# A change to a kernel

A Trainium2 kernel in raw Bass. Each change is traced through the code before it is run; then its result is given, and at the end why.

## The inputs

From the reference program:

~~~python
D_MODEL = 1024
BATCH = 1
SEQ = 256
DEPTH = 2
DEC_BATCH = 8
DEC_SEQ = 8
PAST_LEN = 1024
PAGE_SIZE = 128
N_MIXERS = 2
N_GDN_LAYERS = (DEPTH + 1) // 2
N_NSA_LAYERS = DEPTH // 2
RMS_EPS = 1e-6
GDN_QK_HEADS = 8
GDN_V_HEADS = 16
GDN_DK = 128
GDN_DV = 128
GDN_QK_DIM = GDN_QK_HEADS * GDN_DK
GDN_V_DIM = GDN_V_HEADS * GDN_DV
GDN_CONV_CH = 2 * GDN_QK_DIM + GDN_V_DIM
GDN_CONV_W = 4
GDN_CHUNK = 64
GDN_PROJ = GDN_CONV_CH + GDN_V_DIM + 2 * GDN_V_HEADS
NSA_HEADS = 16
NSA_KV_GROUPS = 4
NSA_GROUP_SIZE = NSA_HEADS // NSA_KV_GROUPS
NSA_DH = 64
NSA_Q_DIM = NSA_HEADS * NSA_DH
NSA_KV_DIM = NSA_KV_GROUPS * NSA_DH
NSA_N_KV = 6
NSA_N_GATES = 3
NSA_PROJ = NSA_Q_DIM + NSA_N_KV * NSA_KV_DIM + NSA_N_GATES * NSA_HEADS
CMP_STRIDE = 16
CMP_LEN = 2 * CMP_STRIDE
CMP_HIDDEN = 256
SEL_BLOCK = 64
SEL_TOPN = 8
WINDOW = 512
NSA_Q_BLOCK = 64
NEG_INF = -1e30
FORCE_SCORE = 1e9
D_FF = 2816
FFN_CONV_W = 3
kernel_name = "hybrid_gdn_nsa_convffn_step"
~~~

The reference program's inputs, by name, type and shape:

~~~text
x_prompt: float32 [1, 256, 1024]
x_sample: float32 [8, 8, 1024]
cache_nsa_kv: float32 [1, 80, 128, 4, 4, 64]
cache_nsa_win: float32 [1, 8, 512, 2, 4, 64]
state_gdn_s: float32 [1, 8, 16, 128, 128]
state_gdn_conv: float32 [1, 8, 3, 4096]
state_ffn_conv: float32 [2, 8, 2, 2816]
page_table: int32 [8, 8]
gdn_norm: float32 [1, 1024]
gdn_w_in: float32 [1, 1024, 6176]
gdn_conv_w: float32 [1, 4, 4096]
gdn_a_log: float32 [1, 16]
gdn_dt_bias: float32 [1, 16]
gdn_out_norm: float32 [1, 128]
gdn_w_out: float32 [1, 2048, 1024]
nsa_norm: float32 [1, 1024]
nsa_w_in: float32 [1, 1024, 2608]
nsa_cmp_pe: float32 [1, 2, 32, 64]
nsa_cmp_w1: float32 [1, 2, 32, 64, 256]
nsa_cmp_w2: float32 [1, 2, 256, 64]
nsa_w_out: float32 [1, 1024, 1024]
ffn_norm: float32 [2, 1024]
ffn_w_up: float32 [2, 1024, 5632]
ffn_conv_w: float32 [2, 3, 2816]
ffn_w_down: float32 [2, 2816, 1024]
final_norm: float32 [1024]
~~~

## The kernel

This version passes the check below. Parts that the changes do not touch are left out, as marked.

~~~python
from contextlib import ExitStack
import numpy as np
import concourse.bass as bass
from concourse import mybir
ALU = mybir.AluOpType
ACT = mybir.ActivationFunctionType
F32 = mybir.dt.float32
F32R = mybir.dt.float32r
I32 = mybir.dt.int32
AX = mybir.AxisListType
P = 128
D = 1024
KD = D // P
TP, NB, TQ = 256, 8, 8
TS = NB * TQ
# ... lines 16 to 27 left out
HEADS, GROUPS, DH = 16, 4, 64
REP = HEADS // GROUPS
Q_DIM = HEADS * DH
KV_DIM = GROUPS * DH
NKV = 6
PAST, PAGE, NPOOL = 1024, 128, 80
NPG = PAST // PAGE
WIN = 512
STRIDE, CLEN, CHID = 16, 32, 256
NSUB = PAST // STRIDE
NCMP = NSUB - 1
PSUB = TP // STRIDE
PCMP = PSUB - 1
# ... lines 41 to 44 left out
MASKED = -1e30
RING = 4
SLOT = NFT * P
# ... lines 48 to 61 left out
def constants():
    parts, where, at = [], {}, 0
# ... lines 64 to 101 left out
    slopes = 2.0 ** (-8.0 * np.arange(1, HEADS + 1) / HEADS)
# ... lines 103 to 115 left out
    new = np.full((P, NB, TS), MASKED)
# ... lines 117 to 135 left out
        self.sem, self.order, self.at, self.first = sem, order, 0, len(order) if lag else 1 if loop else 0
        self.index = {name: n for n, name in enumerate(order)}
        assert len(self.index) == len(order)
    def step(self, name):
        assert self.order[self.at] == name, (name, self.order[self.at])
        self.at = (self.at + 1) % len(self.order)
        return 1
    def count(self, name, it=0):
        return it * len(self.order) + self.index[name] + 1 + self.first
    def all_before(self, it, extra=0):
# ... lines 146 to 164 left out
def build(nc, ins, outs, where, base_cols):
    ctx = ExitStack()
    with ctx:
        def sem(name):
            return ctx.enter_context(nc.semaphore(name))
        def steps(name, order, loop=False, lag=False):
            return Steps(sem(name), order, loop, lag)
# ... lines 172 to 176 left out
        psum = ctx.enter_context(nc.psum_tensor("psum", [P, 8, 512], F32))
# ... lines 178 to 185 left out
        def const(name, parts=P):
            at, n = where[name]
            return tables[0:parts, at:at + n]
        ident, ones = const("ident"), const("ones")
# ... lines 190 to 248 left out
        for tb, rows in ((0, P), (1, P), (2, TS)):
# ... lines 250 to 287 left out
            pe.matmul(psum[:, SUM_BANK, 0:T], ones, rinv, start=True, stop=True).then_inc(pe_steps.sem, pe_steps.step("sum"))
# ... lines 289 to 365 left out
        class NormAhead:
# ... lines 367 to 370 left out
                self.pe_steps = steps(f"{name}_summed", ["sum"])
# ... lines 372 to 381 left out
            def add(self, dve, k):
# ... lines 383 to 398 left out
                pe.matmul(psum[:, SUM_BANK, 0:T], ones, rinv, start=True, stop=True).then_inc(self.pe_steps.sem, self.pe_steps.step("sum"))
            def act_root(self, act):
                act.wait_ge(self.pe_steps.sem, self.pe_steps.count("sum"))
# ... lines 402 to 437 left out
        def stream(sp, name, source, only=None):
# ... lines 439 to 551 left out
        core = space.at
# ... lines 553 to 654 left out
        ea = space.take(1, parts=VH)
# ... lines 656 to 681 left out
            act.activation(ea, a_log, ACT.Exp).then_inc(act_steps.sem, act_steps.step("ea"))
# ... lines 683 to 706 left out
            dve.reciprocal(inv_qk, inv_qk).then_inc(dve_steps.sem, dve_steps.step("inv"))
            for j in range(8):
                normed(j)
            dve.wait_ge(act_steps.sem, act_steps.count("ea"))
# ... lines 711 to 750 left out
            pe.wait_ge(dve_steps.sem, dve_steps.count("inv"))
# ... lines 752 to 792 left out
        both = lambda names: [f"{x}{h}" for x in names for h in range(2)]
# ... lines 794 to 833 left out
        C = dict(
# ... lines 835 to 849 left out
        def sp_compress(sp):
# ... lines 851 to 879 left out
            new = outs["gdn_s_sample"].rearrange("l b h k v -> (l h) k b v")
# ... lines 881 to 915 left out
        def turn_rows(pe, u, m, first=False):
# ... lines 917 to 925 left out
            for j in range(4):
                c0 = (j % 2) * P
# ... lines 928 to 931 left out
        def hidden_part(pe, u, v, n, none_follows=None):
# ... lines 933 to 938 left out
            for t, half, part in HIGH_FIRST[3 * piece:3 * piece + 3]:
# ... lines 940 to 945 left out
                if part == "low_rows" and half == 1:
                    if t == 1:
                        done = C["pe"].step(f"u{m}")
# ... lines 949 to 955 left out
        def compressed_rows(pe, u, v, last_unit=False):
# ... lines 957 to 966 left out
            else:
                for g in range(GROUPS):
                    for t in range(2):
                        for b in range(2):
                            c0 = group_at(g) + b * NCMP
# ... lines 972 to 974 left out
        def copy_turned_rows(act, u, m, first=False, none_follow=()):
# ... lines 976 to 1129 left out
                pe.matmul(psum[:, B_BANK[h], P:2 * P], kS[:, P:2 * P], d["S"][:, 0, :], start=True, stop=True).then_inc(pe_steps.sem, pe_steps.step(f"ks1{h}"))
# ... lines 1131 to 1236 left out
        def rows_of(dve, i, h):
# ... lines 1238 to 1319 left out
                        dve.tensor_tensor(pair(hd[h]["P"][:, 0:n]), pair(psum[:, A_BANK[h], 0:n]),
                                          const(f"level{k}").unsqueeze(1).to_broadcast([P, 2, P]), ALU.mult).then_inc(dve_steps.sem, dve_steps.step(f"p{k}{h}"))
# ... lines 1322 to 1330 left out
                    dve.scalar_tensor_tensor(out=hd[h]["R"][0:TS, 2, :], in0=psum[0:TS, B_BANK[h], 3 * P:4 * P], scalar=col(TS, 2, C_N, i, h),
                                                    in1=hd[h]["R"][0:TS, 2, :], op0=ALU.mult, op1=ALU.add).then_inc(dve_steps.sem, dve_steps.step(f"rs{h}"))
# ... lines 1333 to 1339 left out
                    dve.tensor_copy(hd[h]["S"][:, 0, :], psum[:, B_BANK[h], 0:P]).then_inc(dve_steps.sem, dve_steps.step(f"s1{h}"))
                for h in range(2):
                    dve.wait_ge(pe_steps.sem, pe_steps.count(f"ks1{h}", i))
                    dve.scalar_tensor_tensor(out=hd[h]["R"][:, 1, :], in0=psum[:, B_BANK[h], P:2 * P], scalar=col(P, 1, C_N, i, h),
                                                    in1=hd[h]["R"][:, 1, :], op0=ALU.mult, op1=ALU.add).then_inc(dve_steps.sem, dve_steps.step(f"r1{h}"))
# ... lines 1345 to 1351 left out
                    dve.scalar_tensor_tensor(out=hd[h]["S"][:, 1, :], in0=hd[h]["S"][:, 0, :], scalar=hd[h]["egc"][:, TP - 1:TP],
                                                    in1=psum[:, B_BANK[h], 3 * P:4 * P], op0=ALU.mult, op1=ALU.add).then_inc(dve_steps.sem, dve_steps.step(f"s2{h}"))
# ... lines 1354 to 1465 left out
            dve.reciprocal(inv16, inv16).then_inc(dve_steps.sem, dve_steps.step("inv"))
# ... lines 1467 to 1639 left out
        def nsa_stages():
# ... lines 1641 to 1646 left out
            def table(name, *dims):
                at, n = where[name]
                ap = att[:, at - base_cols:at - base_cols + n]
                if dims:
                    ap = ap.rearrange("p (a b) -> p a b", a=dims[0])
                return ap
            w2 = space.take(4, DH)
            ckT_p = space.take(2, PCMP)
# ... lines 1655 to 1663 left out
            kvT = space.take(12, T)
            rows_s = space.take(NKV * KV_DIM, parts=TS)
            after_rows_s = space.at
            rows_p = space.take(2, NKV * KV_DIM)
# ... lines 1668 to 1677 left out
            K_SEL, V_SEL, K_WIN, V_WIN = (slice(x * KV_DIM, (x + 1) * KV_DIM) for x in (2, 3, 4, 5))
            def stream_in(sp):
                w0 = UNITS["nsa_in"][0]
                w = ins["nsa_w_in"][0].rearrange("(k p) n -> p k n", p=P)
                for n in range(10):
                    sp.wait_ge(unit_done, w0 + n - RING + 1)
                    sl = slot(w0 + n)[:, 0:KD * 256]
                    if n < 4:
                        c0 = (n // 2) * 512 + (n % 2) * P
                        views = [(sl.rearrange("p (k r h d) -> p k r h d", k=KD, r=2, h=2)[:, :, r, h, :],
                                  w[:, :, c0 + 256 * h + DH * r:c0 + 256 * h + DH * (r + 1)]) for h in range(2) for r in range(2)]
                    else:
                        c0 = Q_DIM + (n - 4) * 256
# ... lines 1691 to 1824 left out
            def act_rows(act):
                act_steps, pe_steps = R["act"], R["pe"]
                def silu_rows(kv, name):
                    act.wait_ge(pe_steps.sem, pe_steps.count(name))
                    for t in range(2):
                        last = act.activation(hid_p[:, kv, t * 60:(t + 1) * 60], psum[:, 6 + kv, CHID + t * 60:CHID + (t + 1) * 60], ACT.Silu,
                                              bias=pe_bias[:, 2 * kv + t:2 * kv + t + 1])
# ... lines 1832 to 1898 left out
            o_parts = space.take(2, 6, DH, off=ring_at + 2 * SLOT + 2 * Q_DIM)
            space.at = ring_at + 3 * SLOT
            qs, s0, s1, p1 = space.take(TP), space.take(2, 2, P), space.take(2, 2, TP), space.take(2, 4 * P)
            assert space.at <= cut
            space.at = idle_at + KD * T
            p0, sc_p, mx_p, sm_p, c_p = space.take(2, 2 * P), space.take(2, 2 * PCMP), space.take(2, 6), space.take(2, 6), space.take(2, 6)
# ... lines 1905 to 1911 left out
            pT = space.take(12, P, off=dead + 2 * PAST)
# ... lines 1913 to 1915 left out
            pc = space.take(2, 2 * P, off=xpg_at + 2 * WIN + 64, parts=PCMP)
            assert xpg_at + 2 * WIN + 64 + 4 * P <= xpg_at + 2 * (GP + TP + NB * (GP + TQ)) * 2 + 8 * 27
            space.at = work
            v_sel = space.take(NPG, KV_DIM)
# ... lines 1920 to 1923 left out
            sc = sc_wide[:, 0:NCMP]
            pcT = space.take(P, parts=NCMP)
# ... lines 1926 to 1931 left out
            pTn = space.take(2 * P, parts=TS)
            o_wide = space.take(P)
            o_s = o_wide[:, 0:DH]
            assert space.at <= size
# ... lines 1936 to 1946 stand in the diff
            FIRST_BANKS = (3, 0, 1, 2, 6, 7)
            v_in, k_out, v_out, zeroed = sem("sample_v_in"), sem("key_window_stored"), sem("value_window_stored"), sem("q2_zeroed")
            win_out = outs["win_sample"].rearrange("l b w c j d -> (l b) w (c j d)")
            LAST = NB - 1
            def stream_mixed(sp):
# ... lines 1952 to 1957 left out
                def store_window(it, c0, src, done):
                    dst = win_out[bass.ds(it, 1)].rearrange("o w c -> (o w) c")[:, c0:c0 + KV_DIM]
                    sp.dma_start(dst[0:P - TQ, :], src[TQ:P, 0, :]).then_inc(done, 16)
                    sp.dma_start(dst[P - TQ:WIN - TQ, :].rearrange("(t p) c -> p t c", p=P), src[:, 1:, :]).then_inc(done, 16)
                for n in range(2):
                    load_out(n)
                sp.sem_inc(k_out, 16)
                sp.sem_inc(v_out, 16)
                sp.wait_ge(stage_closed, 4 * 8)
                with sp.Fori(0, NB) as it:
                    sp.wait_ge(kw_in, 16 * (it + 1))
                    store_window(it, 0, k_win, k_out)
                    for g in range(NPG):
                        page = sp.value_load(pages_sb[0:1, bass.ds(NPG * it + NB * NPG + g, 1)], min_val=0, max_val=NPOOL - 1)
# ... lines 1972 to 1994 left out
            def pe_turn_keys(pe, n, it, first=False):
# ... lines 1996 to 1999 left out
                if not first:
                    pe.wait_ge(A["act"].sem, A["act"].count(f"t{n - 1}", it) if n else A["act"].count("t5", it - 1))
                b = FIRST_BANKS[n] if first else T_BANK_K
                for j in range(4):
                    src = k_sel[:, 4 * (n % 2) + j, :] if n < 4 else k_win[:, j, :]
                    gp = n // 2 if n < 4 else n - 4
                    last = pe.transpose(psum[:, b, j * P:(j + 1) * P], src[:, gp * P:(gp + 1) * P], ident)
                last.then_inc(A["pe"].sem, A["pe"].step(f"t{n}"))
            def act_turn_keys(act, n, it, first=False):
                act.wait_ge(A["pe"].sem, A["pe"].count(f"t{n}", it))
                dst = kT[:, n // 2, 512 * (n % 2):512 * (n % 2 + 1)] if n < 4 else kTw[:, n - 4, :]
                act.copy(dst, psum[:, FIRST_BANKS[n] if first else T_BANK_K, :]).then_inc(A["act"].sem, A["act"].step(f"t{n}"))
            def pe_compressed_scores(pe, it):
                for g in range(GROUPS):
                    lo = slice(64 * (g % 2), 64 * (g % 2) + DH)
                    last = pe.matmul(psum[32 * g:32 * g + 32, Y_BANK, 0:NCMP], q2[lo, g // 2, :], ck_now[lo, g // 2, :], start=True, stop=True)
                last.then_inc(A["pe"].sem, A["pe"].step("cmp"))
            def pe_turn_compressed(pe, it):
                pe.wait_ge(A["dve"].sem, A["dve"].count("pcmp", it))
                pe.transpose(psum[:, Z_BANK, 0:P], sc_wide, ident).then_inc(A["pe"].sem, A["pe"].step("pc"))
            def pe_importance(pe, it):
                pe.wait_ge(A["dve"].sem, A["dve"].count("pc", it))
                pe.matmul(psum[:, Z_BANK, P:P + FREE_BLKS], pcT, table("overlap")[0:NCMP, :], start=True, stop=True).then_inc(A["pe"].sem, A["pe"].step("ir"))
            def pe_importance_sum(pe, it):
# ... lines 2024 to 2030 stand in the diff
                pe_turn_keys(pe, 1, 0, first=True)
                pe_compressed_scores(pe, 0)
                pe_turn_keys(pe, 2, 0, first=True)
                pe_turn_compressed(pe, 0)
                pe_importance(pe, 0)
                pe_turn_keys(pe, 3, 0, first=True)
                pe_importance_sum(pe, 0)
# ... lines 2038 to 2052 stand in the diff
                    for g in range(GROUPS):
                        done = pe.matmul(psum[group_rows[g], bank_, c0:c0 + n], q2[rows_of[g % 2], g // 2, :], keys(rows_of[g % 2], g // 2), start=True, stop=True)
                    return done
                def sequence_outputs(c0, pieces):
                    for n, (p_of, v_of) in enumerate(pieces):
                        for g in range(GROUPS):
# ... lines 2059 to 2079 stand in the diff
                    pe_turn_keys(pe, 0, it)
                    pe.wait_ge(ds.sem, ds.count("ssn", i))
                    pe.wait_ge(A["act"].sem, A["act"].count("q", it))
                    pe_turn_keys(pe, 1, it)
                    pe_compressed_scores(pe, it)
                pe.wait_ge(as_.sem, as_.count("ewin", i))
# ... lines 2086 to 2092 stand in the diff
                    for x in range(2):
                        pe.transpose(b[:, x * P:(x + 1) * P], s0[:, h, x, :], ident)
                        done = pe.transpose(b[0:PCMP, (2 + x) * P:(3 + x) * P], sc_p[:, h, x * PCMP:(x + 1) * PCMP], ident)
                done.then_inc(ps.sem, ps.step("ta"))
                pe.wait_ge(as_.sem, as_.count("esel", i))
                pe.wait_ge(ds.sem, ds.count("oT1", i - 1))
                for j in range(8):
                    done = pe.transpose(psum[:, X_BANK[j // 4], (j % 4) * P:(j % 4 + 1) * P], ss[:, j * P:(j + 1) * P], ident)
                done.then_inc(ps.sem, ps.step("pts"))
                pe.transpose(psum[0:TS, Z_BANK, 0:P], ss[:, PAST:], ident)
                pe.transpose(psum[0:TS, Z_BANK, P:2 * P], sw[:, WIN:], ident).then_inc(ps.sem, ps.step("ptn"))
                pe.wait_ge(as_.sem, as_.count("pc", i))
                for h in range(2):
                    o = psum[:, P_BANK[h], 0:4 * DH].rearrange("p (b d) -> p b d", b=4)
                    for t in range(2):
                        pe.matmul(o[:, 3 * t, :], pc[:, h, t * P:(t + 1) * P], cv_p[:, (2 * gp + h) * DH:(2 * gp + h + 1) * DH], start=True, stop=True)
                    for x, vc in ((0, V_SEL), (1, V_WIN)):
                        done = pe.matmul(o[:, 1 + x, :], p0[:, h, x * P:(x + 1) * P], rows_p[:, 0, head_cols(vc, h)], start=True, stop=True)
# ... lines 2111 to 2123 stand in the diff
                sequence_outputs(0, [(lambda r: pcT[:, r], lambda c: cv_now[:, c])]).then_inc(ps.sem, ps.step("ocmp"))
# ... lines 2125 to 2139 stand in the diff
                pe.wait_ge(as_.sem, as_.count("p1", i))
# ... lines 2141 to 2147 stand in the diff
                    pe_importance_sum(pe, it)
                    pe_turn_keys(pe, 4, it)
                    pe_turn_keys(pe, 5, it)
                    pe.wait_ge(A["dve"].sem, A["dve"].count("is", it))
                pe.wait_ge(ds.sem, ds.count("red", i))
                pe.transpose(psum[:, Z_BANK, 0:P], o_wide, ident).then_inc(ps.sem, ps.step("ot"))
            def act_take_q(act, it):
                act.copy(ck_now, ckT[:, :, bass.ds(NCMP * it, NCMP)])
                done = act.copy(q2.rearrange("p a (r q) -> p (a r) q", r=4), qT[:, :, bass.ds(TP + TQ * it, TQ)])
                done.then_inc(A["act"].sem, A["act"].step("q"))
            def act_take_values(act, it):
                act.copy(cv_now, one(cv[:, bass.ds(it, 1), :])).then_inc(A["act"].sem, A["act"].step("cv"))
            def act_compressed(act, it):
# ... lines 2161 to 2167 stand in the diff
                act_take_q(act, 0)
                act_turn_keys(act, 0, 0, first=True)
                act_turn_keys(act, 1, 0, first=True)
                act_compressed(act, 0)
# ... lines 2172 to 2195 stand in the diff
                    act.wait_ge(ps.sem, ps.count("sel", i))
                    act_take_q(act, it)
                    act_turn_keys(act, 0, it)
                    act_turn_keys(act, 1, it)
                act.wait_ge(ps.sem, ps.count("ptw", i))
                act.copy(pT[:, 8:12, :], psum[:, X_BANK[2], :].rearrange("p (a b) -> p a b", a=4)).then_inc(as_.sem, as_.step("ptw"))
                act.wait_ge(ds.sem, ds.count("msel", i))
                act.activation(ss, ss, ACT.Exp, bias=mx[:, 1:2], accum_out=sm[:, 1:2]).then_inc(as_.sem, as_.step("esel"))
                act.wait_ge(ps.sem, ps.count("ta", i))
                act.copy(p0, psum[:, P_BANK[0]:P_BANK[1] + 1, 0:2 * P]).then_inc(as_.sem, as_.step("p0"))
                act.copy(pc, psum[0:PCMP, P_BANK[0]:P_BANK[1] + 1, 2 * P:4 * P]).then_inc(as_.sem, as_.step("pc"))
# ... lines 2207 to 2230 stand in the diff
                dve.wait_ge(A["pe"].sem, A["pe"].count("cmp", it))
                dve.tensor_tensor(sc, psum[:, Y_BANK, 0:NCMP], table("bias_cmp"), ALU.add).then_inc(a.sem, a.step("scmp"))
                dve.wait_ge(a.sem, a.count("scmp", it))
                dve.tensor_reduce(mx[:, 0:1], sc, AX.X, ALU.max, negate=True).then_inc(a.sem, a.step("mcmp"))
            def dve_compressed_scale(dve, it):
                a = A["dve"]
                dve.wait_ge(A["act"].sem, A["act"].count("ecmp", it))
                dve.reciprocal(sm[:, 0:1], sm[:, 0:1]).then_inc(a.sem, a.step("icmp"))
                dve.wait_ge(a.sem, a.count("icmp", it))
                dve.tensor_scalar(sc, sc, sm[:, 0:1], None, ALU.mult).then_inc(a.sem, a.step("pcmp"))
            def dve_take(dve, name, dst, src, it):
                dve.wait_ge(A["pe"].sem, A["pe"].count(name, it))
                dve.tensor_copy(dst, src).then_inc(A["dve"].sem, A["dve"].step(name))
            def dve_rank(dve, it):
                a = A["dve"]
                dve.wait_ge(a.sem, a.count("is", it))
                other = imp.unsqueeze(1).to_broadcast([P, n14, n14])
                this = imp.unsqueeze(2).to_broadcast([P, n14, n14])
# ... lines 2249 to 2251 left out
                dve.tensor_tensor(cmpe, cmpe, table("earlier", n14), ALU.mult).then_inc(a.sem, a.step("eqe"))
                dve.wait_ge(a.sem, a.count("eqe", it))
                dve.tensor_tensor(cmpg, cmpg, cmpe, ALU.add).then_inc(a.sem, a.step("gte"))
                dve.wait_ge(a.sem, a.count("gte", it))
                dve.tensor_reduce(rank, cmpg, AX.X, ALU.add).then_inc(a.sem, a.step("rank"))
# ... lines 2257 to 2263 stand in the diff
                dve_compressed_max(dve, 0)
                dve_compressed_scale(dve, 0)
                dve_take(dve, "pc", pcT, psum[0:NCMP, Z_BANK, 0:P], 0)
# ... lines 2267 to 2294 stand in the diff
                dve.tensor_tensor(sw[:, WIN:], psum[:, Y_BANK, 128:128 + TS], new, ALU.add).then_inc(ds.sem, ds.step("swn"))
                dve.wait_ge(ds.sem, ds.count("swn", i))
                dve.tensor_reduce(mx[:, 2:3], sw, AX.X, ALU.max, negate=True).then_inc(ds.sem, ds.step("mwin"))
# ... lines 2298 to 2311 stand in the diff
                if not last:
                    dve_compressed_max(dve, it)
                if not last:
                    dve_compressed_scale(dve, it)
                dve.wait_ge(ps.sem, ps.count("ptn", i))
# ... lines 2317 to 2330 stand in the diff
                dve.reciprocal(sm[:, 1:3], sm[:, 1:3]).then_inc(ds.sem, ds.step("inv"))
                dve.wait_ge(ds.sem, ds.count("inv", i))
                gate = one(gate_s[:, bass.ds(i, 1), :])
                dve.tensor_copy(cc[:, 0:1], gate[:, 0:1])
                dve.tensor_tensor(cc[:, 1:3], sm[:, 1:3], gate[:, 1:3], ALU.mult).then_inc(ds.sem, ds.step("c"))
                if not last:
                    dve.wait_ge(ps.sem, ps.count("ocmp", i))
                    dve_take(dve, "pc", pcT, psum[0:NCMP, Z_BANK, 0:P], it)
                dve.wait_ge(as_.sem, as_.count("eb", i))
                dve.reciprocal(sm_p[:, :, 4:6], sm_p[:, :, 4:6]).then_inc(ds.sem, ds.step("invb"))
                dve.wait_ge(ds.sem, ds.count("invb", i))
                dve.tensor_tensor(c_p[:, :, 4:6], sm_p[:, :, 4:6], gates[:, :, 4:6], ALU.mult).then_inc(ds.sem, ds.step("cb"))
                if not last:
                    dve_take(dve, "ir", imp_r, psum[:, Z_BANK, P:P + n14], it)
                dve.wait_ge(ps.sem, ps.count("o", i))
                dve.wait_ge(ds.sem, ds.count("c", i))
# ... lines 2347 to 2358 stand in the diff
                if not last:
                    dve_rank(dve, it)
                dve.wait_ge(ps.sem, ps.count("ot", i))
                ot = psum[0:DH, Z_BANK, 0:P].rearrange("p (t e q) -> p t e q", t=8, e=2)
                for e in range(2):
                    dve.tensor_copy(hT[64 * e:64 * e + DH, :, bass.ds(TP + TQ * i, TQ)], ot[:, :, e, :]).then_inc(ds.sem, ds.step(f"oT{e}"))
            out_blocks = [(tb, half) for tb in range(2) for half in range(2)]
            def pe_prompt_out(pe):
                pe.wait_ge(M["dve"].sem, M["dve"].count("redb", LAST))
                for n, (tb, half) in enumerate(out_blocks):
                    for j in range(4):
                        g, r2 = 2 * half + j // 2, j % 2
                        c0 = (4 * (g // 2) + 2 * r2) * DH
                        last = pe.transpose(psum[:, n, j * P:(j + 1) * P], o_tok[:, tb, g % 2, c0:c0 + P], ident)
                    last.then_inc(AO["pe"].sem, AO["pe"].step(f"g{n}"))
            def prompt_out(eng, kind):
                for n, (tb, half) in enumerate(out_blocks):
                    if n % 2 == (kind == "act"):
                        eng.wait_ge(AO["pe"].sem, AO["pe"].count(f"g{n}"))
                        (eng.tensor_copy if kind == "dve" else eng.copy)(
                            hT[:, 4 * half:4 * half + 4, tb * P:(tb + 1) * P], psum[:, n, :].rearrange("p (a b) -> p a b", a=4)).then_inc(AO[kind].sem, AO[kind].step(f"g{n}"))
# ... lines 2380 to 2421 left out
        def final_stage():
# ... lines 2423 to 2441 left out
            def copy(eng, kind):
                for n in range(6):
                    if n % 2 == (kind == "dve"):
                        dst, src = y[:, n // 2, 512 * (n % 2):512 * (n % 2) + 512], psum[:, Y_BANK[n], :]
                        scale = inv_rows[:, n // 2:n // 2 + 1]
                        ins_ = eng.tensor_scalar(dst, src, scale, None, ALU.mult) if kind == "dve" else eng.activation(dst, src, ACT.Copy, scale=scale)
                        ins_.then_inc(s[kind].sem, s[kind].step(f"g{n}"))
# ... lines 2449 to 2665 left out
def kernel(**inputs):
# ... lines 2667 to 2678 left out
    outs = {name: nc.dram_tensor(f"out_{name}_dram", shape, _mybir.dt.float32, kind="ExternalOutput").ap()
# ... lines 2680 to 2683 left out
~~~

## The check

Each version is built for the chip and then run in the instruction-level simulator with its race detector on. The run must end, and the outputs must be finite and agree with the reference within bounds. A version can fail by a data race, a semaphore race, a deadlock, NaN or inf, wrong values, a read of memory that it has not written, or a refusal by the build. The simulator fills memory that was never written with NaN and refuses most reads of bytes that still belong to an earlier tile. The race detector takes semaphore waits and drains, with what follows from them, as order. Queue order serves between TensorE's matmuls and transposes, except in the row-tile case below; on another engine it does not order a compute instruction's write after an earlier compute instruction's read, whatever the distance. It also counts as data races, when nothing orders them, two engines on one PSUM bank and 32-partition quadrant, reads included; two matmuls from different row tiles of one tiling mode into one bank and quadrant; and two Pool instructions in which different Q7 cores both read or both write the same 16 partitions, the cores being counted from each operand's start partition. A wait on an engine's compute instruction covers its earlier compute instructions. Most reads of SBUF or PSUM bytes last written under another tensor's name are refused, padding included.

## Change 1, to the kernel above

~~~diff
--- before.py
+++ after.py
@@ -1936,11 +1936,12 @@
             A = dict(pe=steps("ahead_pe", ["t0", "t1", "cmp", "t2", "pc", "ir", "t3", "is", "t4", "t5"]),
                      act=steps("ahead_act", ["q", "t0", "t1", "ecmp", "t2", "t3", "t4", "t5", "cv"]),
                      dve=steps("ahead_dve", ["scmp", "mcmp", "icmp", "pcmp", "pc", "ir", "is", "gt", "eq", "eqe", "gte", "rank", "pen"]))
-            M = dict(pe=steps("mixed_pe", ["sa", "win", "sel", "ptw", "ta", "pts", "ptn", "oa", "sb", "ocmp", "o", "tb", "ob", "ot"], lag=True),
-                     act=steps("mixed_act", ["ea", "ewin", "ptw", "esel", "p0", "pc", "pts", "eb", "p1", "q"], lag=True),
-                     dve=steps("mixed_dve", ["s00", "s01", "sc0", "sc1", "m0", "mc", "swin", "swn", "mwin", "ssel", "ssn", "spen", "msel", "pv",
-                                             "inva", "ca", "ptn", "mula", "reda", "s10", "s11", "m1", "inv", "c", "invb", "cb", "mul", "red",
-                                             "mulb", "redb", "oT0", "oT1"], lag=True))
+            AHEAD = ["s00_next", "s01_next", "sc0_next", "sc1_next", "m0_next", "mc_next"]
+            M = dict(pe=steps("mixed_pe", ["win", "sel", "ptw", "ta", "pts", "ptn", "oa", "sb", "ocmp", "o", "sa_next", "tb", "ob", "ot"], lag=True),
+                     act=steps("mixed_act", ["ewin", "ptw", "esel", "p0", "pc", "pts", "q_next", "eb", "p1", "ea_next"], lag=True),
+                     dve=steps("mixed_dve", ["swin", "swn", "mwin", "ssel", "ssn", "pv", "spen", "msel",
+                                             "inva", "ca", "ptn", "mula", "reda", "s10", "s11", "m1", "inv", "c", "invb", "cb", "mul", "red"] + AHEAD
+                                            + ["mulb", "redb", "oT0", "oT1"], lag=True))
             AO = dict(pe=steps("prompt_out_pe", [f"g{n}" for n in range(4)]),
                       dve=steps("prompt_out_dve", ["g0", "g2"]), act=steps("prompt_out_act", ["g1", "g3"]))
             X_BANK, T_BANK_K, Y_BANK, Z_BANK, P_BANK = (0, 1, 2), 3, 4, 5, (6, 7)
@@ -2024,7 +2025,7 @@
                 pe.wait_ge(A["dve"].sem, A["dve"].count("ir", it))
                 pe.matmul(psum[:, Z_BANK, 2 * P:2 * P + FREE_BLKS], table("group_sum"), imp_r, start=True, stop=True).then_inc(A["pe"].sem, A["pe"].step("is"))
             def pe_mixed(pe):
-                pe.sem_inc(M["pe"].sem, M["pe"].first)
+                pe.sem_inc(M["pe"].sem, M["pe"].first - 1)
                 pe.wait_ge(zeroed, 2)
                 pe_turn_keys(pe, 0, 0, first=True)
                 pe.wait_ge(A["act"].sem, A["act"].count("q", 0))
@@ -2038,15 +2039,26 @@
                 pe_turn_keys(pe, 4, 0, first=True)
                 pe_turn_keys(pe, 5, 0, first=True)
                 pe.wait_ge(A["act"].sem, A["act"].count("t5", 0))
-                with pe.Fori(0, 4) as i:
-                    pe_mixed_part(pe, i, 0)
+                pe.wait_ge(M["act"].sem, M["act"].first - 1)
+                pe_prompt_scores(pe, 0).then_inc(M["pe"].sem, 1)
+                with pe.Fori(0, 3) as i:
+                    pe_mixed_part(pe, i, 0, 0)
+                pe_mixed_part(pe, 3, 0, 1)
                 with pe.Fori(4, LAST) as i:
-                    pe_mixed_part(pe, i, 1)
-                pe_mixed_part(pe, LAST, 1, last=True)
-            def pe_mixed_part(pe, i, gp, last=False):
+                    pe_mixed_part(pe, i, 1, 1)
+                pe_mixed_part(pe, LAST, 1, 1, last=True)
+            rows_of = [slice(64 * h, 64 * h + DH) for h in range(2)]
+            def pe_prompt_scores(pe, gp):
+                for c0, keys in ((0, 4), (P, 8)):
+                    for h in range(2):
+                        pe.matmul(psum[:, P_BANK[h], c0:c0 + P], qs[rows_of[h], 0:P], kvT[rows_of[h], keys + gp, 0:P], start=True, stop=True)
+                for t in range(2):
+                    for h in range(2):
+                        done = pe.matmul(psum[:, P_BANK[h], 256 + 16 * t:256 + 16 * t + PCMP], qs[rows_of[h], t * P:(t + 1) * P], ckT_p[rows_of[h], gp, :], start=True, stop=True)
+                return done
+            def pe_mixed_part(pe, i, gp, gp_next, last=False):
                 ps, ds, as_ = M["pe"], M["dve"], M["act"]
                 it = i + 1
-                rows_of = [slice(64 * h, 64 * h + DH) for h in range(2)]
                 head_cols = lambda x, h: slice(x.start + (2 * gp + h) * DH, x.start + (2 * gp + h + 1) * DH)
                 group_rows = [slice(32 * g, 32 * g + 32) for g in range(GROUPS)]
                 def sequence_scores(bank_, c0, n, keys):
@@ -2059,21 +2071,13 @@
                             done = pe.matmul(psum[group_rows[g], X_BANK[2], c0:c0 + DH], p_of(group_rows[g]), v_of(slice(g * DH, (g + 1) * DH)),
                                              start=(n == 0), stop=(n == len(pieces) - 1))
                     return done
-                pe.wait_ge(as_.sem, as_.count("q", i - 1))
-                pe.wait_ge(ds.sem, ds.count("mulb", i - 1))
-                for c0, keys in ((0, 4), (P, 8)):
-                    for h in range(2):
-                        pe.matmul(psum[:, P_BANK[h], c0:c0 + P], qs[rows_of[h], 0:P], kvT[rows_of[h], keys + gp, 0:P], start=True, stop=True)
-                for t in range(2):
-                    for h in range(2):
-                        if t == 1 and h == 1:
-                            pe.wait_ge(A["act"].sem, A["act"].count("t5", i))
-                            pe.wait_ge(A["dve"].sem, A["dve"].count("scmp", i))
-                        done = pe.matmul(psum[:, P_BANK[h], 256 + 16 * t:256 + 16 * t + PCMP], qs[rows_of[h], t * P:(t + 1) * P], ckT_p[rows_of[h], gp, :], start=True, stop=True)
-                done.then_inc(ps.sem, ps.step("sa"))
+                pe.wait_ge(A["act"].sem, A["act"].count("t5", i))
+                pe.wait_ge(A["dve"].sem, A["dve"].count("scmp", i))
+                pe.wait_ge(ds.sem, ds.count("mul", i - 1))
                 sequence_scores(Y_BANK, 128, TS, lambda lo, x: kvT[lo, 8 + x, TP:T])
                 sequence_scores(Y_BANK, 64, TS, lambda lo, x: kvT[lo, 4 + x, TP:T])
                 sequence_scores(X_BANK[2], 0, WIN, lambda lo, x: kTw[lo, x, :]).then_inc(ps.sem, ps.step("win"))
+                pe.wait_ge(ds.sem, ds.count("mulb", i - 1))
                 sequence_scores(X_BANK[0], 0, 512, lambda lo, x: kT[lo, x, 0:512])
                 sequence_scores(X_BANK[1], 0, 512, lambda lo, x: kT[lo, x, 512:1024]).then_inc(ps.sem, ps.step("sel"))
                 if not last:
@@ -2086,7 +2090,7 @@
                 for j in range(4):
                     done = pe.transpose(psum[:, X_BANK[2], j * P:(j + 1) * P], sw[:, j * P:(j + 1) * P], ident)
                 done.then_inc(ps.sem, ps.step("ptw"))
-                pe.wait_ge(as_.sem, as_.count("ea", i))
+                pe.wait_ge(as_.sem, as_.count("ea_next", i - 1))
                 pe.wait_ge(ds.sem, ds.count("pv", i))
                 for h in range(2):
                     b = psum[:, P_BANK[h], :]
@@ -2111,13 +2115,12 @@
                 done.then_inc(ps.sem, ps.step("oa"))
                 if not last:
                     pe_turn_keys(pe, 2, it)
-                pe.wait_ge(ds.sem, ds.count("mula", i))
-                pe.wait_ge(as_.sem, as_.count("ptw", i))
+                pe.wait_ge(as_.sem, as_.count("pts", i))
                 pe.wait_ge(A["act"].sem, A["act"].count("cv", i))
                 pe.wait_ge(v_in, 144 * (i + 1))
                 for c0, keys in ((0, 4), (TP, 8)):
                     for h in range(2):
-                        done = pe.matmul(psum[:, P_BANK[h], c0:c0 + TP], qs[rows_of[h], P:TP], kvT[rows_of[h], keys + gp, 0:TP], start=True, stop=True)
+                        done = pe.matmul(psum[:, X_BANK[h], c0:c0 + TP], qs[rows_of[h], P:TP], kvT[rows_of[h], keys + gp, 0:TP], start=True, stop=True)
                 done.then_inc(ps.sem, ps.step("sb"))
                 if not last:
                     pe_turn_compressed(pe, it)
@@ -2125,15 +2128,18 @@
                 old = lambda p_at, v, j: (lambda r: pT[:, p_at + j, r], lambda c: v[:, j, c])
                 new = lambda at, vc: (lambda r: pTn[:, at + r.start:at + r.stop], lambda c: rows_s[:, vc.start + c.start:vc.start + c.stop])
                 sequence_outputs(2 * DH, [old(8, v_win, j) for j in range(4)] + [new(P, V_WIN)])
-                pe.wait_ge(as_.sem, as_.count("pts", i))
-                sequence_outputs(DH, [old(0, v_sel, j) for j in range(8)] + [new(0, V_SEL)]).then_inc(ps.sem, ps.step("o"))
+                done = sequence_outputs(DH, [old(0, v_sel, j) for j in range(8)] + [new(0, V_SEL)])
+                done.then_inc(ps.sem, ps.step("o") + (ps.step("sa_next") if last else 0))
                 if not last:
                     pe_importance(pe, it)
+                    pe.wait_ge(ds.sem, ds.count("mula", i))
+                    pe.wait_ge(as_.sem, as_.count("q_next", i))
+                    pe_prompt_scores(pe, gp_next).then_inc(ps.sem, ps.step("sa_next"))
                 pe.wait_ge(as_.sem, as_.count("eb", i))
                 for h in range(2):
                     for x in range(2):
                         for y in range(2):
-                            done = pe.transpose(psum[:, P_BANK[h], (2 * x + y) * P:(2 * x + y + 1) * P], s1[:, h, x, y * P:(y + 1) * P], ident)
+                            done = pe.transpose(psum[:, X_BANK[h], (2 * x + y) * P:(2 * x + y + 1) * P], s1[:, h, x, y * P:(y + 1) * P], ident)
                 done.then_inc(ps.sem, ps.step("tb"))
                 if not last:
                     pe_turn_keys(pe, 3, it)
@@ -2141,7 +2147,7 @@
                 for h in range(2):
                     for x, vc in ((0, V_SEL), (1, V_WIN)):
                         for y in range(2):
-                            done = pe.matmul(psum[:, P_BANK[h], x * DH:(x + 1) * DH], p1[:, h, (2 * x + y) * P:(2 * x + y + 1) * P], rows_p[:, y, head_cols(vc, h)],
+                            done = pe.matmul(psum[:, X_BANK[h], x * DH:(x + 1) * DH], p1[:, h, (2 * x + y) * P:(2 * x + y + 1) * P], rows_p[:, y, head_cols(vc, h)],
                                              start=(y == 0), stop=(y == 1))
                 done.then_inc(ps.sem, ps.step("ob"))
                 if not last:
@@ -2161,7 +2167,7 @@
                 act.wait_ge(A["dve"].sem, A["dve"].count("mcmp", it))
                 act.activation(sc, sc, ACT.Exp, bias=mx[:, 0:1], accum_out=sm[:, 0:1]).then_inc(A["act"].sem, A["act"].step("ecmp"))
             def act_mixed(act):
-                act.sem_inc(M["act"].sem, M["act"].first - 1)
+                act.sem_inc(M["act"].sem, M["act"].first - 2)
                 act.wait_ge(zeroed, 2)
                 act_take_pair(act, 0).then_inc(M["act"].sem, 1)
                 act.wait_ge(cmp_in, 32)
@@ -2172,24 +2178,24 @@
                 for n in range(2, 6):
                     act_turn_keys(act, n, 0, first=True)
                 act_take_values(act, 0)
-                with act.Fori(0, 4) as i:
-                    act_mixed_part(act, i)
-                with act.Fori(4, LAST) as i:
+                act.wait_ge(M["dve"].sem, M["dve"].first)
+                act_prompt_exponents(act).then_inc(M["act"].sem, 1)
+                with act.Fori(0, LAST) as i:
                     act_mixed_part(act, i)
                 act_mixed_part(act, LAST, last=True)
             def act_take_pair(act, it):
                 return act.copy(qs, one(qT[:, bass.ds(it, 1), 0:TP]))
+            def exponent(act, s, h, x):
+                return act.activation(s, s, ACT.Exp, bias=mx_p[:, h, x:x + 1], accum_out=sm_p[:, h, x:x + 1])
+            def act_prompt_exponents(act):
+                for h in range(2):
+                    for x in range(2):
+                        exponent(act, s0[:, h, x, :], h, 1 + x)
+                        done = exponent(act, sc_p[:, h, x * PCMP:(x + 1) * PCMP], h, 3 * x)
+                return done
             def act_mixed_part(act, i, last=False):
                 ps, ds, as_ = M["pe"], M["dve"], M["act"]
                 it = i + 1
-                def exponent(s, h, x):
-                    return act.activation(s, s, ACT.Exp, bias=mx_p[:, h, x:x + 1], accum_out=sm_p[:, h, x:x + 1])
-                act.wait_ge(ds.sem, ds.count("mc", i))
-                for h in range(2):
-                    for x in range(2):
-                        exponent(s0[:, h, x, :], h, 1 + x)
-                        done = exponent(sc_p[:, h, x * PCMP:(x + 1) * PCMP], h, 3 * x)
-                done.then_inc(as_.sem, as_.step("ea"))
                 act.wait_ge(ds.sem, ds.count("mwin", i))
                 act.activation(sw, sw, ACT.Exp, bias=mx[:, 2:3], accum_out=sm[:, 2:3]).then_inc(as_.sem, as_.step("ewin"))
                 if not last:
@@ -2207,24 +2213,26 @@
                 if not last:
                     act_compressed(act, it)
                 act.wait_ge(ps.sem, ps.count("pts", i))
-                act.copy(pT[:, 0:8, :].rearrange("p (y a) b -> p y (a b)", y=2), psum[:, X_BANK[0]:X_BANK[1] + 1, :]).then_inc(as_.sem, as_.step("pts"))
+                act.copy(pT[:, 0:8, :].rearrange("p (y a) b -> p y (a b)", y=2), psum[:, X_BANK[0]:X_BANK[1] + 1, :]).then_inc(as_.sem, as_.step("pts") + (as_.step("q_next") if last else 0))
                 if not last:
                     act_turn_keys(act, 2, it)
+                    act.wait_ge(ps.sem, ps.count("sb", i))
+                    act_take_pair(act, it).then_inc(as_.sem, as_.step("q_next"))
                 act.wait_ge(ds.sem, ds.count("m1", i))
                 for h in range(2):
                     for x in range(2):
-                        done = exponent(s1[:, h, x, :], h, 4 + x)
+                        done = exponent(act, s1[:, h, x, :], h, 4 + x)
                 done.then_inc(as_.sem, as_.step("eb"))
+                act.wait_ge(ps.sem, ps.count("tb", i))
+                act.copy(p1, psum[:, X_BANK[0]:X_BANK[1] + 1, :]).then_inc(as_.sem, as_.step("p1"))
                 if not last:
                     act_turn_keys(act, 3, it)
-                act.wait_ge(ps.sem, ps.count("tb", i))
-                act.copy(p1, psum[:, P_BANK[0]:P_BANK[1] + 1, :]).then_inc(as_.sem, as_.step("p1"))
-                if not last:
-                    act_take_pair(act, it).then_inc(as_.sem, as_.step("q"))
                     act_turn_keys(act, 4, it)
                     act_turn_keys(act, 5, it)
                     act.wait_ge(ps.sem, ps.count("ocmp", i))
                     act_take_values(act, it)
+                    act.wait_ge(ds.sem, ds.count("mc_next", i))
+                    act_prompt_exponents(act).then_inc(as_.sem, as_.step("ea_next"))
             n14 = FREE_BLKS
             def dve_compressed_max(dve, it):
                 a = A["dve"]
@@ -2257,7 +2265,7 @@
                 dve.wait_ge(a.sem, a.count("rank", it))
                 dve.tensor_scalar(pen, rank, FREE_TOP - 0.5, MASKED, ALU.is_ge, ALU.mult).then_inc(a.sem, a.step("pen"))
             def dve_mixed(dve):
-                dve.sem_inc(M["dve"].sem, M["dve"].first)
+                dve.sem_inc(M["dve"].sem, M["dve"].first - len(AHEAD))
                 for x in (sc_wide, o_wide):
                     dve.memset(x, 0.0).then_inc(zeroed, 1)
                 dve.wait_ge(zeroed, 2)
@@ -2267,28 +2275,35 @@
                 dve_take(dve, "ir", imp_r, psum[:, Z_BANK, P:P + n14], 0)
                 dve_take(dve, "is", imp, psum[:, Z_BANK, 2 * P:2 * P + n14], 0)
                 dve_rank(dve, 0)
-                with dve.Fori(0, 4) as i:
-                    dve_mixed_part(dve, i, 0)
+                dve.wait_ge(M["pe"].sem, M["pe"].first)
+                before_loop = M["dve"].first - len(AHEAD)
+                dve_prompt_scores(dve, 0, 0, lambda name: 1, lambda name: before_loop + AHEAD.index(name) + 1)
+                with dve.Fori(0, 3) as i:
+                    dve_mixed_part(dve, i, 0, 0)
+                dve_mixed_part(dve, 3, 0, 1)
                 with dve.Fori(4, LAST) as i:
-                    dve_mixed_part(dve, i, 1)
-                dve_mixed_part(dve, LAST, 1, last=True)
-            def dve_mixed_part(dve, i, gp, last=False):
+                    dve_mixed_part(dve, i, 1, 1)
+                dve_mixed_part(dve, LAST, 1, 1, last=True)
+            def slopes_of(i, gp):
+                return [table("slopes")[:, bass.ds(i + 4 * gp + 4 * h, 1)] for h in range(2)]
+            def dve_prompt_scores(dve, i, gp, step, count):
+                ds, slopes = M["dve"], slopes_of(i, gp)
+                for h in range(2):
+                    dve.scalar_tensor_tensor(out=s0[:, h], in0=table("dist0").unsqueeze(1).to_broadcast([P, 2, P]), scalar=slopes[h],
+                                             in1=psum[:, P_BANK[h], 0:256].rearrange("p (a b) -> p a b", a=2), op0=ALU.mult, op1=ALU.add).then_inc(ds.sem, step(f"s0{h}_next"))
+                for h in range(2):
+                    dve.scalar_tensor_tensor(out=sc_p[:, h].rearrange("p (a b) -> p a b", a=2), in0=table("cdist", 2), scalar=slopes[h],
+                                             in1=psum[:, P_BANK[h], 256:288].rearrange("p (a b) -> p a b", a=2)[:, :, 0:PCMP], op0=ALU.mult, op1=ALU.add).then_inc(ds.sem, step(f"sc{h}_next"))
+                dve.wait_ge(ds.sem, count("s01_next"))
+                dve.tensor_reduce(mx_p[:, :, 1:3], s0, AX.X, ALU.max, negate=True).then_inc(ds.sem, step("m0_next"))
+                dve.wait_ge(ds.sem, count("sc1_next"))
+                dve.tensor_reduce(mx_p[:, :, 0:4:3], sc_p.rearrange("p h (a b) -> p h a b", a=2), AX.X, ALU.max, negate=True).then_inc(ds.sem, step("mc_next"))
+            def dve_mixed_part(dve, i, gp, gp_next, last=False):
                 ps, ds, as_ = M["pe"], M["dve"], M["act"]
                 it = i + 1
-                slopes = [table("slopes")[:, bass.ds(i + 4 * gp + 4 * h, 1)] for h in range(2)]
-                banks = psum[:, P_BANK[0]:P_BANK[1] + 1, :]
+                slopes = slopes_of(i, gp)
+                p_banks, x_banks = psum[:, P_BANK[0]:P_BANK[1] + 1, :], psum[:, X_BANK[0]:X_BANK[1] + 1, :]
                 gates = gate_pairs[:, :, bass.ds(6 * i, 6)]
-                dve.wait_ge(ps.sem, ps.count("sa", i))
-                for h in range(2):
-                    dve.scalar_tensor_tensor(out=s0[:, h], in0=table("dist0").unsqueeze(1).to_broadcast([P, 2, P]), scalar=slopes[h],
-                                             in1=psum[:, P_BANK[h], 0:256].rearrange("p (a b) -> p a b", a=2), op0=ALU.mult, op1=ALU.add).then_inc(ds.sem, ds.step(f"s0{h}"))
-                for h in range(2):
-                    dve.scalar_tensor_tensor(out=sc_p[:, h].rearrange("p (a b) -> p a b", a=2), in0=table("cdist", 2), scalar=slopes[h],
-                                             in1=psum[:, P_BANK[h], 256:288].rearrange("p (a b) -> p a b", a=2)[:, :, 0:PCMP], op0=ALU.mult, op1=ALU.add).then_inc(ds.sem, ds.step(f"sc{h}"))
-                dve.wait_ge(ds.sem, ds.count("s01", i))
-                dve.tensor_reduce(mx_p[:, :, 1:3], s0, AX.X, ALU.max, negate=True).then_inc(ds.sem, ds.step("m0"))
-                dve.wait_ge(ds.sem, ds.count("sc1", i))
-                dve.tensor_reduce(mx_p[:, :, 0:4:3], sc_p.rearrange("p h (a b) -> p h a b", a=2), AX.X, ALU.max, negate=True).then_inc(ds.sem, ds.step("mc"))
                 new = one(table("bias_new", NB)[:, bass.ds(i, 1), :])
                 dve.wait_ge(ps.sem, ps.count("win", i))
                 dve.tensor_tensor(sw[:, 0:WIN], psum[:, X_BANK[2], :], table("bias_win"), ALU.add).then_inc(ds.sem, ds.step("swin"))
@@ -2298,14 +2313,14 @@
                 dve.wait_ge(ps.sem, ps.count("sel", i))
                 dve.tensor_tensor(ss[:, 0:PAST].rearrange("p (a b) -> p a b", a=2), psum[:, X_BANK[0]:X_BANK[1] + 1, :], table("bias_sel", 2), ALU.add).then_inc(ds.sem, ds.step("ssel"))
                 dve.tensor_tensor(ss[:, PAST:], psum[:, Y_BANK, 64:64 + TS], new, ALU.add).then_inc(ds.sem, ds.step("ssn"))
+                dve.wait_ge(as_.sem, as_.count("ea_next", i - 1))
+                dve.tensor_tensor(sc_p, sc_p, table("cvalid").unsqueeze(1).to_broadcast([P, 2, 2 * PCMP]), ALU.mult).then_inc(ds.sem, ds.step("pv"))
                 dve.wait_ge(ds.sem, ds.count("ssn", i))
                 dve.wait_ge(A["dve"].sem, A["dve"].count("pen", i))
                 blocks = ss[:, SELB:SELB * (1 + n14)].rearrange("p (a b) -> p a b", a=n14)
                 dve.tensor_tensor(blocks, blocks, pen.unsqueeze(2).to_broadcast([P, n14, SELB]), ALU.add).then_inc(ds.sem, ds.step("spen"))
                 dve.wait_ge(ds.sem, ds.count("spen", i))
                 dve.tensor_reduce(mx[:, 1:2], ss, AX.X, ALU.max, negate=True).then_inc(ds.sem, ds.step("msel"))
-                dve.wait_ge(as_.sem, as_.count("ea", i))
-                dve.tensor_tensor(sc_p, sc_p, table("cvalid").unsqueeze(1).to_broadcast([P, 2, 2 * PCMP]), ALU.mult).then_inc(ds.sem, ds.step("pv"))
                 dve.reciprocal(sm_p[:, :, 0:4], sm_p[:, :, 0:4]).then_inc(ds.sem, ds.step("inva"))
                 dve.wait_ge(ds.sem, ds.count("inva", i))
                 dve.tensor_tensor(c_p[:, :, 0:4], sm_p[:, :, 0:4], gates[:, :, 0:4], ALU.mult).then_inc(ds.sem, ds.step("ca"))
@@ -2317,14 +2332,14 @@
                 dve.tensor_copy(pTn, psum[0:TS, Z_BANK, 0:2 * P]).then_inc(ds.sem, ds.step("ptn"))
                 dve.wait_ge(ps.sem, ps.count("oa", i))
                 dve.wait_ge(ds.sem, ds.count("ca", i))
-                dve.tensor_tensor(o_parts[:, :, 0:4, :], banks[:, :, 0:4 * DH].rearrange("p h (b d) -> p h b d", b=4),
+                dve.tensor_tensor(o_parts[:, :, 0:4, :], p_banks[:, :, 0:4 * DH].rearrange("p h (b d) -> p h b d", b=4),
                                   c_p[:, :, 0:4].unsqueeze(3).to_broadcast([P, 2, 4, DH]), ALU.mult).then_inc(ds.sem, ds.step("mula"))
                 dve.wait_ge(ds.sem, ds.count("mula", i))
                 dve.tensor_reduce(o_tok[:, 0, :, bass.ds(DH * i, DH)], o_parts[:, :, 0:3, :].rearrange("p h b d -> p h d b"), AX.X, ALU.add).then_inc(ds.sem, ds.step("reda"))
                 dve.wait_ge(ps.sem, ps.count("sb", i))
                 for h in range(2):
                     dve.scalar_tensor_tensor(out=s1[:, h], in0=table("dist1").unsqueeze(1).to_broadcast([P, 2, TP]), scalar=slopes[h],
-                                             in1=psum[:, P_BANK[h], :].rearrange("p (a b) -> p a b", a=2), op0=ALU.mult, op1=ALU.add).then_inc(ds.sem, ds.step(f"s1{h}"))
+                                             in1=psum[:, X_BANK[h], :].rearrange("p (a b) -> p a b", a=2), op0=ALU.mult, op1=ALU.add).then_inc(ds.sem, ds.step(f"s1{h}"))
                 dve.wait_ge(ds.sem, ds.count("s11", i))
                 dve.tensor_reduce(mx_p[:, :, 4:6], s1, AX.X, ALU.max, negate=True).then_inc(ds.sem, ds.step("m1"))
                 dve.wait_ge(as_.sem, as_.count("esel", i))
@@ -2347,12 +2362,15 @@
                 parts = mixed_parts.rearrange("p (b d) -> p b d", b=3)
                 dve.tensor_tensor(parts, psum[:, X_BANK[2], 0:3 * DH].rearrange("p (b d) -> p b d", b=3), cc.unsqueeze(2).to_broadcast([P, 3, DH]), ALU.mult).then_inc(ds.sem, ds.step("mul"))
                 dve.wait_ge(ds.sem, ds.count("mul", i))
-                dve.tensor_reduce(o_s, parts.rearrange("p b d -> p d b"), AX.X, ALU.add).then_inc(ds.sem, ds.step("red"))
+                summed = dve.tensor_reduce(o_s, parts.rearrange("p b d -> p d b"), AX.X, ALU.add)
+                summed.then_inc(ds.sem, ds.step("red") + (sum(ds.step(x) for x in AHEAD) if last else 0))
                 if not last:
+                    dve.wait_ge(ps.sem, ps.count("sa_next", i))
+                    dve_prompt_scores(dve, it, gp_next, ds.step, lambda name: ds.count(name, i))
                     dve_take(dve, "is", imp, psum[:, Z_BANK, 2 * P:2 * P + n14], it)
                 dve.wait_ge(ps.sem, ps.count("ob", i))
                 dve.wait_ge(ds.sem, ds.count("cb", i))
-                dve.tensor_tensor(o_parts[:, :, 4:6, :], banks[:, :, 0:2 * DH].rearrange("p h (b d) -> p h b d", b=2),
+                dve.tensor_tensor(o_parts[:, :, 4:6, :], x_banks[:, :, 0:2 * DH].rearrange("p h (b d) -> p h b d", b=2),
                                   c_p[:, :, 4:6].unsqueeze(3).to_broadcast([P, 2, 2, DH]), ALU.mult).then_inc(ds.sem, ds.step("mulb"))
                 dve.wait_ge(ds.sem, ds.count("mulb", i))
                 dve.tensor_reduce(o_tok[:, 1, :, bass.ds(DH * i, DH)], o_parts[:, :, 3:6, :].rearrange("p h b d -> p h d b"), AX.X, ALU.add).then_inc(ds.sem, ds.step("redb"))
~~~

### Trace

1. The diff, hunk by hunk.
 - Order lists: `M["pe"]` keeps 14 names (`sa` becomes `sa_next`). `M["act"]` keeps 10 (`q_next`, `ea_next`). `M["dve"]` keeps 32, with six AHEAD names between `red` and `mulb`, and `pv` moved before `spen`.
 - PE prologue: `sem_inc` of 13, then `pe_prompt_scores(pe, 0)` into banks 6 and 7. Loops are 0..2, 3, 4..6 and 7.
 - PE part, head: the prompt scores leave; `mul` and `mulb` waits now guard bank 2 and banks 0, 1.
 - PE `ta`: waits `ea_next` of i-1.
 - PE `sb`: banks 6, 7 become 0, 1; waits on `mula` and `ptw` are replaced by `pts`.
 - PE tail: `sa_next` is issued after `o`, behind `mula` and `q_next`; `tb` and `ob` move to banks 0, 1.
 - ACT: `ea` becomes `ea_next` at the end of the part; `q_next` follows `sb`; `p1` reads banks 0, 1 before `t3`.
 - DVE: `dve_prompt_scores` in the prologue and after `red`; `s1` and `mulb` read banks 0, 1.

2. Semaphore starts. With lag, `first` is the list length. PE: 13 + 1 = 14, and DVE waits for 14. ACT: 8, then `act_take_pair` makes 9, which PE awaits as `first - 1`; the exponents make 10. `ea_next` at i-1 = -1 is -10 + 9 + 1 + 10 = 10, which agrees. DVE: 26 plus six makes 32, which ACT awaits. Inside the prologue `s01_next` is 26 + 1 + 1 = 28 and `sc1_next` is 30, both right. `mulb` at -1 is 29, met by the third prologue increment; that only delays PE and DVE does not depend on it. Closed.

3. Step order in the bodies. PE issues win, sel, ptw, ta, pts, ptn, oa, sb, ocmp, o, sa_next, tb, ob, ot, as listed. DVE issues ssn, pv, spen, msel and later red, the six, mulb. For i = 7, `o` adds 2, `red` adds 7 and `pts` adds 2, so later counts stay aligned. The Trainium skill's overview says compute semaphores increment by 1; whether that bars a larger engine increment is not settled by the printed lines.

4. Could the new chain deadlock? In trip i, DVE after `red` waits `sa_next`. PE reaches it through `mula` (earlier on DVE) and `q_next`, which ACT issues after `sb`. ACT's `ea_next` waits `mc_next`, which follows `sa_next`. PE's `tb` needs `eb`, from `m1`, earlier on DVE. `p1` precedes `t3` on ACT, and PE issues `tb` before `t3`. No cycle in trips 0, 3 or 6; trip 7 skips these.

5. The moved prompt scores. Bank 6/7 readers before `sa_next` are ACT `p0` and `pc` (PE waits `pc`) and DVE `mula` (waited directly). In the prologue, `t4` and `t5` used banks 6, 7, and PE waits ACT `t5`. `qs` is overwritten by `act_take_pair` only after `sb`, the last PE reader. `s0` and `sc_p` are rewritten by DVE after `sa_next`, which follows PE's `ta`. The ACT exponents write `sm_p` columns 0 to 3 after `mc_next`, past DVE's `ca`. Closed.

6. Banks 0 and 1 as the second home of `sb`. `sb` overwrites what ACT `pts` read: `pe.wait_ge(as_.sem, as_.count("pts", i))`. `tb` overwrites what DVE's `s1` read: `eb` follows `m1`, which follows `s11`. `ob` waits `p1`. The next trip's `sel` waits `mulb`. Bank 2 in the next trip waits `mul`. `ptw` comes earlier than `pts` on ACT, so dropping that wait is covered.

7. What else did the removed `pe.wait_ge(ds.sem, ds.count("mula", i))` order? On the DVE queue the sequence is `dve_compressed_max`, `dve_compressed_scale`, then `dve.wait_ge(ps.sem, ps.count("ptn", i))`, `dve.tensor_copy(pTn, psum[0:TS, Z_BANK, 0:2 * P])` stepping `ptn`, then `oa`/`ca` waits, then `mula`. So `mula` covered `ptn`, a read of bank 5 and the write of `pTn`. Among the PE uses after the old wait point are `pe_turn_compressed`, whose transpose writes `psum[:, Z_BANK, 0:P]`, and `sequence_outputs(2 * DH, ... [new(P, V_WIN)])` and `sequence_outputs(DH, ... [new(0, V_SEL)])`, which read `pTn[:, at + r.start:...]`. Is `ptn` still awaited some other way?

8. The remaining PE waits between PE's `ptn` transposes and those uses, trip i = 0 (it = 1):
 - `as_ pc`: ACT has by then waited `mwin`, `msel`, `ta`; all sit before DVE `ptn`.
 - `t2`'s wait on ACT `t1`: earlier on ACT than `pc` or `pts`.
 - `as_ pts`: behind `act_compressed`, which waits DVE `mcmp`. `mcmp` comes before `icmp`, `pcmp` and `ptn`.
 - `cv` at 0: done in the ACT prologue.
 - `v_in` at 144: DMA completions; SP's issuing waits, and the head of `pe_turn_keys`, are in left-out lines. They would have to wait for this very trip's `ptn` to help, which no printed line suggests.
 - `pe_turn_compressed` waits `A["dve"].count("pcmp", it)`. `pcmp` is the DVE instruction immediately before the `ptn` copy, so its increment says nothing about that copy.
 
9. Following that through. PE passes `pcmp` and transposes `sc_wide` into bank 5, columns 0 to 127, all 128 partitions. At that moment DVE may only be starting its copy out of bank 5, partitions 0 to 63, columns 0 to 255. Same bank, same quadrants, even the same bytes: a write after read with no edge. The Trainium skill on PSUM says a TensorE write and a VectorE read in one bank and quadrant at once is a `PSUM_COLLISION`, and the hardware does not arbitrate. Immediately after, `ocmp` and the window outputs run, and the last window piece reads `pTn[:, P:2P]` in SBUF, which the same unordered copy writes. The later `mula` wait stands after `o`, too late. Before the change, `mula` stood ahead of both.

10. Trip 7: no `pe_turn_compressed` runs, but `sequence_outputs` still reads `pTn` with no `ptn` wait, and here not even `pcmp` is awaited. Trips 1 to 6 repeat trip 0. Stale `pTn` would hold the previous trip's probabilities, or at i = 0 whatever the memory held before, but the unordered access itself comes first.

11. Rest of the changed code. `pv` runs after `ea_next` of i-1, and `inva` follows it, so `sm_p` is finished. PE's `ta` waits `pv`. `rows_of` is assigned in `nsa_stages` before either PE function is called. New operands are old shapes in banks 0, 1 or 6, 7, with no GpSimd access to PSUM. The adjacent-bank slice `x_banks` is bank 0 to 1, valid.

12. Weighing. The counters, the bank rotation and the queue order hold. The fault is the lost cover of `mula` over DVE `ptn`: first on bank 5 against `pe_turn_compressed` in trip 0, then on `pTn` against the window and selected outputs. It is missing on every schedule as an ordering edge, although timing decides whether values go wrong. Only a wait in the left-out SP lines or the head of `pe_turn_keys` could close it. A data race report is the expected first failure; stale or unwritten `pTn` is the lesser alternative.

Verdict before the run: it fails with a data race (chance of passing: 7 in 100).

### Result

The version failed with a data race.

~~~text
PsumBankConflict: PSUM bank conflict (core 0): PE WRITE(psum) and the earlier DVE READ(psum) both use PSUM bank 5, partitions 0-31, and nothing orders them: the earlier instruction is DVE instruction #1177 and engine PE is only synchronized with DVE instructions through #1176.
Prior Instruction I-14303 : DVE TensorCopy wait:S[mixed_pe]>=R[DVE_tmp_14300] out=[dt.float32@sbuf_stages_set+29652:[[30232, 64], [1, 256]]] in=[dt.float32@psum_set+2560:[[4096, 64], [1, 256]]]  update:S[mixed_dve]++1
Current Instruction I-8082 :  PE Matmult wait:S[ahead_dve]>=R[PE_tmp_8079] out=[dt.float32@psum_set+2560:[[4096, 128], [1, 128]]] in=[dt.float32@sbuf_resident_set:[[22840, 128], [1, 128]], dt.float32@sbuf_stages_set+25739:[[30232, 128], [1, 128]]] start_tensor_calc=True stop_tensor_calc=True is_transpose=True tile_size=(128, 128) tile_position=(0, 0)  update:S[ahead_pe]++1
~~~

## Trying a fix

Steps 7 to 10 found this fault. DVE instruction #1177 is the `ptn` copy out of bank 5; PE is synchronized only through #1176, `pcmp`, when it transposes `sc_wide` there. A wait that covers `ptn` is needed, in trip 7 too, where only `pTn` is exposed.

~~~diff
--- before.py
+++ after.py
@@ -2123,4 +2123,5 @@
                         done = pe.matmul(psum[:, X_BANK[h], c0:c0 + TP], qs[rows_of[h], P:TP], kvT[rows_of[h], keys + gp, 0:TP], start=True, stop=True)
                 done.then_inc(ps.sem, ps.step("sb"))
+                pe.wait_ge(ds.sem, ds.count("ptn", i))
                 if not last:
                     pe_turn_compressed(pe, it)
~~~

The wait stands before `pe_turn_compressed` and both later `pTn` readers, outside `if not last`, so it serves all eight trips. DVE reaches `ptn` through `cmp`, `ecmp` and PE `ptn`, none of which depends on PE work after `sb`, so no cycle arises. No step or count is added, and `sb` keeps its new banks. What remains is a second fault that the first report hid, likely only in a left-out wait or in the reused memory of the prologue. Chance of passing: 86 in 100.

The patched version passed the check.

The run confirms that a `ptn` wait placed after `sb` closes the race, with no second fault behind it; the patched version was not run on a chip. It cures the fault and keeps the new banks and order. In trips 0 to 6 the next PE work is the conflicting transpose, which must come after the copy in any case; in trip 7 `ocmp` waits too, although it does not read `pTn`. By the printed code the wait could also stand beside the `pts` wait, ahead of `sb`.

## Why change 1 failed

The deciding rule, in the check and in the Trainium skill's PSUM page, is that a TensorE write and a VectorE read need an order on each bank and quadrant. Before the change `pe.wait_ge(ds.sem, ds.count("mula", i))` gave it, since a wait on an engine's compute instruction covers its earlier compute instructions. A chip is exposed too: that page reports error 1004 and wrong data when such accesses overlap. Whether this kernel's timing makes them overlap was not run.

The trace in hindsight. Steps 7 to 9 decided it, and they hold. Recounted: list lengths 14, 10 and 32; starts 13 + 1 = 14, 9 + 1 = 10 and 26 + 6 = 32; `mulb` at -1 is 29.

The failing run settles step 8's doubt about left-out SP lines and the head of `pe_turn_keys`: neither orders this pair. The trip number is not named; the first trip is likely. The unordered `pTn` read of steps 9 and 10 was not reported, since bank 5 came first; the patched version closes it with the same wait, including for the last trip. Step 3's doubt about increments above 1 on a chip remains open.

To carry over. When a change drops or moves a wait on another engine, list every earlier instruction of that engine which the wait also covered, and find for each the order that remains ahead of the next conflicting access to what it reads or writes, PSUM being counted by bank and quadrant.
